# A change to a kernel

A Trainium2 kernel in raw Bass. Each change is traced through the code before it is run; then its result is given, and at the end why.

## The inputs

From the reference program:

~~~python
D_MODEL = 1024
BATCH = 1
SEQ = 1024
DEPTH = 2
Q_BLOCK = 128
NEG_INF = -1e30
MLA_HEADS = 8
MLA_Q_LORA = 256
MLA_KV_LORA = 128
MLA_NOPE_DIM = 64
MLA_ROPE_DIM = 32
MLA_V_DIM = 64
MLA_QK_DIM = MLA_NOPE_DIM + MLA_ROPE_DIM
ROPE_THETA = 10000.0
CONV_CHANNELS = 512
CONV_WIDTH = 31
MIX0_IN = MLA_Q_LORA + MLA_KV_LORA + MLA_ROPE_DIM + 2 * CONV_CHANNELS
MIX0_OUT = MLA_HEADS * MLA_V_DIM + CONV_CHANNELS
NSA_HEADS = 16
NSA_KV_GROUPS = 2
NSA_HEADS_PER_GROUP = NSA_HEADS // NSA_KV_GROUPS
NSA_HEAD_DIM = 64
NSA_KV_WIDTH = NSA_KV_GROUPS * NSA_HEAD_DIM
NSA_IN = NSA_HEADS * NSA_HEAD_DIM + 6 * NSA_KV_WIDTH + 3 * NSA_HEADS
CMP_BLOCK = 32
CMP_STRIDE = 16
CMP_HIDDEN = 128
SLC_BLOCK = 64
SLC_TOP_N = 8
WINDOW = 256
FORCE_SCORE = 1e4
MOE_GROUPS = 4
MOE_EXPERTS_PER_GROUP = 8
MOE_EXPERTS = MOE_GROUPS * MOE_EXPERTS_PER_GROUP
MOE_TOP_K = 2
MOE_HIDDEN = 256
MOE_ROW_BLOCK = 128
kernel_name = "hybrid_mla_conformer_nsa_hmoe"
~~~

The reference program's inputs, by name, type and shape:

~~~text
x: float32 [1, 1024, 1024]
positions: int32 [1, 1024]
norm_mix: float32 [2, 1024]
norm_ffn: float32 [2, 1024]
mix0_w_in: float32 [1, 1024, 1440]
mla_q_a_norm: float32 [1, 256]
mla_w_uq: float32 [1, 256, 768]
mla_kv_a_norm: float32 [1, 128]
mla_w_ukv: float32 [1, 128, 1024]
mla_q_norm: float32 [1, 96]
mla_k_norm: float32 [1, 96]
conv_dw_w: float32 [1, 31, 512]
conv_dw_b: float32 [1, 512]
conv_ln_g: float32 [1, 512]
conv_ln_b: float32 [1, 512]
mix0_w_out: float32 [1, 1024, 1024]
nsa_w_in: float32 [1, 1024, 1840]
nsa_q_norm: float32 [1, 64]
nsa_k_norm_cmp: float32 [1, 64]
nsa_k_norm_slc: float32 [1, 64]
nsa_k_norm_win: float32 [1, 64]
nsa_cmp_pe_k: float32 [1, 32, 64]
nsa_cmp_w1_k: float32 [1, 2048, 128]
nsa_cmp_w2_k: float32 [1, 128, 64]
nsa_cmp_pe_v: float32 [1, 32, 64]
nsa_cmp_w1_v: float32 [1, 2048, 128]
nsa_cmp_w2_v: float32 [1, 128, 64]
nsa_w_out: float32 [1, 1024, 1024]
moe_router_group: float32 [2, 1024, 4]
moe_router_group_b: float32 [2, 4]
moe_router_expert: float32 [2, 1024, 32]
moe_router_expert_b: float32 [2, 32]
moe_w_gate: float32 [2, 32, 1024, 256]
moe_w_up: float32 [2, 32, 1024, 256]
moe_w_down: float32 [2, 32, 256, 1024]
~~~

## The kernel

This version passes the check below. Parts that the changes do not touch are left out, as marked.

~~~python
from contextlib import ExitStack
import numpy as np
import concourse.bass as bass
from concourse import mybir
F32 = mybir.dt.float32
I32 = mybir.dt.int32
U32 = mybir.dt.uint32
ALU = mybir.AluOpType
ACT = mybir.ActivationFunctionType
X_AXIS = mybir.AxisListType.X
P = 128
SEQ = 1024
TILES = SEQ // P
# ... lines 14 to 16 left out
BANK = 512
# ... lines 18 to 27 left out
QK = NOPE + ROPE
# ... lines 29 to 47 left out
    def sem(self, name):
        s = self.stack.enter_context(self.nc.semaphore(f"{self.name}_{name}"))
        Phase.numbers.append(s.num)
        return s
# ... lines 52 to 54 left out
    for first, last in zip([n for n in numbers if n - 1 not in numbers], ends):
# ... lines 56 to 60 left out
        self.eng, self.sem, self.n = eng, sem, 0
    def link(self, ins):
        self.n += 1
        ins.then_inc(self.sem, 1)
        self.eng.wait_ge(self.sem, self.n)
def over(ap, shape):
    return ap.broadcast_to(list(shape))
SMALL_ROWS = TILES + 3 * (CONV // P) + LATENT // P
def load_first(sp, A, x_view, x_rows, x_here, gain, gain_here, taps_rows, small_rows, pos_rows, small_here, w_in, w_here):
# ... lines 70 to 79 left out
    for name in ("conv_dw_b", "conv_ln_g", "conv_ln_b", "mla_q_a_norm", "mla_kv_a_norm"):
        rows = A[name][0].rearrange("(c p) -> c p", p=P)
# ... lines 82 to 85 left out
def first_norm(nc, x_rows, x_here, gain, gain_here, ident, ones, h_cols, scratch, taps_rows, small_rows, pos_rows, small_here,
               taps, small_cols):
    with Phase(nc, "norm0") as ph:
# ... lines 89 to 101 left out
        with nc.Block() as block:
# ... lines 103 to 156 left out
            def _(dve):
# ... lines 158 to 162 left out
                def scale(t):
# ... lines 164 to 191 left out
PAD = TAPS - 1
PE_TAPS = 12
DVE_TAPS = TAPS - PE_TAPS
FIRST_TILES = CONV_TILES - 1
def conv_tap(dve, j, ct, gated, taps, bias, conv, tapped, done):
    to = conv[:, CONV_TILES, :] if j % 2 else conv[:, ct, :]
    shifted, w = gated[ct][:, j:j + SEQ], taps[:, ct, j:j + 1]
# ... lines 199 to 212 left out
def mix0_input(nc, h_cols, w_in, w_in_here, latents, lat_sum, conv, gated, taps, bias, pos, sin, cos, scratch, sig, ident, diag):
    HALVES = SEQ // BANK
    WIDTH = TILES * HALF
    with Phase(nc, "mix0in") as ph:
        freq = ph.sb("freq", [P, HALF])
        ang, turns, shifted = (scratch[:, i * WIDTH:(i + 1) * WIDTH].rearrange("p (t h) -> p t h", t=TILES) for i in range(3))
# ... lines 219 to 330 left out
def project_out(nc, name, layer, o_cols, w_view, x_rows, early_w, early_here, ident, logits, h_dram, x_kept, A, mask_room=None):
# ... lines 332 to 338 left out
    with Phase(nc, name) as ph:
# ... lines 340 to 362 left out
        with nc.Block() as block:
# ... lines 364 to 460 left out
            def _(dve):
# ... lines 462 to 476 left out
                def scale(t):
# ... lines 478 to 514 left out
def mla_inputs(nc, latents, lat_sum, q_cols, k_cols, v_rows, conv, gated, taps, conv_bias, conv_out_cols, ln_g, ln_b,
# ... lines 516 to 525 left out
    with Phase(nc, "mlain") as ph:
# ... lines 527 to 550 left out
        with nc.Block() as block:
# ... lines 552 to 646 left out
            def _(act):
                def scale_latent(t):
                    for p, (lo, hi) in enumerate(((0, Q_LORA), (Q_LORA, Q_LORA + KV_LORA))):
                        act.activation(latents[:, t, lo:hi], latents[:, t, lo:hi], ACT.Copy,
                                       scale=lat_rstd[:, p, t:t + 1]).then_inc(lat_ready, 1)
# ... lines 652 to 726 left out
            def _(dve):
# ... lines 728 to 737 left out
                def rotate(t):
# ... lines 739 to 741 left out
                    rows = qk[:, b]
                    dve.tensor_tensor(rows, rows, over(rstd[:, b, :].unsqueeze(2), (P, HEADS2, QK)), ALU.mult).then_inc(scaled, 1)
# ... lines 744 to 782 left out
                dve.tensor_scalar(lat_sum[:, 0, :], lat_sum[:, 0, :], 1.0 / Q_LORA, RMS_EPS, ALU.mult, ALU.add).then_inc(own, 1)
                dve.tensor_scalar(lat_sum[:, 1, :], lat_sum[:, 1, :], 1.0 / KV_LORA, RMS_EPS, ALU.mult, ALU.add).then_inc(own, 1)
                dve.wait_ge(own, 2)
                dve.reciprocal(lat_sum[:, :, :], lat_sum[:, :, :]).then_inc(own, 1)
# ... lines 787 to 818 left out
def attend(nc, name, steps, ident, loads=None, prepare=None, room=None):
    S = len(steps)
    BR = len(steps[0]["branches"])
    SUB = 2 * BR
    LAST = BR - 1
    AHEAD = 3 if BR == 1 else 4
    BUFS = AHEAD + 1
# ... lines 826 to 838 left out
    with Phase(nc, name) as ph:
# ... lines 840 to 843 left out
        top = ph.sb("top", [P, BUFS, SUB])
# ... lines 845 to 847 left out
        s_ps = [ph.ps(f"scores{h}", (P, 2 * BANK)) for h in range(2)]
        t_ps = [ph.ps(f"turn{i}") for i in range(TURNS)]
        o_ps = ph.ps("values")
        (scored, masked, bias_ready, exp_done, inv_ready, scaled, turned, copied_act, copied_dve, valued, added) = (
            ph.sem(n) for n in ("scored", "masked", "bias", "exp", "inv", "scaled", "turned", "copied_act",
# ... lines 853 to 858 left out
        def copy_group(eng, op, n, sem):
            s, r, lo, hi = flat[n]
            w = 2 * (hi - lo) * P
            eng.wait_ge(turned, n + 1)
            if n >= PT_BUFS:
                eng.wait_ge(valued, n - PT_BUFS + 1)
            op(turned_probs[n % PT_BUFS][:, 0:w], t_ps[n % TURNS][:, 0:w]).then_inc(sem, 1)
        with nc.Block() as block:
# ... lines 867 to 871 left out
            def _(pe):
# ... lines 873 to 877 left out
                def score(s, r):
# ... lines 879 to 888 left out
                    last.then_inc(scored, 1)
                def turn(n):
# ... lines 891 to 898 left out
                    last.then_inc(turned, 1)
                def value(n):
# ... lines 901 to 903 left out
                    if n == first[s] and s:
                        pe.wait_ge(added, s)
# ... lines 906 to 911 left out
                    last.then_inc(valued, 1)
# ... lines 913 to 964 left out
            def _(dve):
                def mask(s, i):
# ... lines 967 to 970 left out
                    dve.wait_ge(scored, BR * s + r + 1)
                    if s >= BUFS and i == 0:
                        dve.wait_ge(turned, first[s - BUFS + 1])
                    dve.tensor_tensor_reduce(part(s, r, h), scores_of(s, r, h), br["mask"], 1.0, -3e38, ALU.add, ALU.max,
                                             top[:, s % BUFS, i:i + 1]).then_inc(masked, 1)
                def biased(s, r):
                    dve.wait_ge(masked, SUB * s + 2 * (r + 1))
                    b, at = s % BUFS, slice(2 * r, 2 * r + 2)
                    if steps[s]["minus"] is None:
                        dve.tensor_scalar(bias[:, b, at], top[:, b, at], -steps[s]["scale"][0], None, ALU.mult).then_inc(bias_ready, 1)
                    else:
                        dve.tensor_tensor(bias[:, b, at], top[:, b, at], steps[s]["minus"], ALU.mult).then_inc(bias_ready, 1)
# ... lines 983 to 986 left out
                def add(s):
                    dve.wait_ge(valued, first[s + 1])
                    to = steps[s]["out"]
                    if steps[s]["add"]:
                        dve.tensor_tensor(to, o_ps[:, 0:P], to, ALU.add).then_inc(added, 1)
                    else:
                        dve.tensor_copy(to, o_ps[:, 0:P]).then_inc(added, 1)
# ... lines 994 to 1027 left out
def mla_attention(nc, q_cols, k_cols, v_rows, causal, o_cols, ident, rows_to_clear, loads):
    with Phase(nc, "mla") as ph:
        cleared = ph.sem("cleared")
        def clear_rows(sp, masked):
            for rows in rows_to_clear:
                for h in range(D // BANK):
                    sp.dma_start(rows[:, h * BANK:(h + 1) * BANK], causal[:, 0:BANK]).then_inc(cleared, 16)
            loads(sp, masked)
            sp.wait_ge(cleared, 16 * len(rows_to_clear) * (D // BANK))
        scale = QK ** -0.5
# ... lines 1038 to 1059 left out
CAP = P // 2
# ... lines 1061 to 1109 left out
def route(nc, name, logits, ident, ones, index, order, order_ready, gates, extra_end, turn_no,
          x_rows, y, loads):
    with Phase(nc, name) as ph:
# ... lines 1113 to 1171 left out
        (made, carry_made, own, exps_ready, exped, weighted, summed, ranked, token_hot_ready, gate_hot_ready, row_hot_ready, indexed) = (ph.sem(n) for n in (
            "made", "carry_made", "own", "exps_ready", "exped", "weighted", "summed", "ranked", "token_hot", "gate_hot", "row_hot", "indexed"))
        MADE = 11 + 2 * GROUPS
        with nc.Block() as block:
# ... lines 1176 to 1180 left out
            def _(pool):
# ... lines 1182 to 1205 left out
                pool.wait_ge(weighted, 1)
# ... lines 1207 to 1232 left out
            def _(act):
                act.wait_ge(exps_ready, 1)
                act.activation(parts[:, :, :], parts[:, :, :], ACT.Exp).then_inc(exped, 1)
                act.wait_ge(exps_ready, 2)
                act.activation(ratio[:, :], ratio[:, :], ACT.Exp).then_inc(exped, 1)
            @block.vector
            def _(dve):
# ... lines 1240 to 1270 left out
                dve.wait_ge(exped, 2)
# ... lines 1272 to 1276 left out
                dve.tensor_tensor(token_gates[:, 1, :], token_gates[:, 0, :], ratio[:, :], ALU.mult).then_inc(weighted, 1)
# ... lines 1278 to 1343 left out
def experts(nc, name, layer, w, w_here, ident, ones, index, order, order_ready, more, gates,
# ... lines 1345 to 1351 left out
    with Phase(nc, name) as ph:
# ... lines 1353 to 1360 left out
        own, more_ready = ph.sem("own"), ph.sem("more")
# ... lines 1362 to 1390 left out
        with nc.Block() as block:
# ... lines 1392 to 1451 left out
            def _(pe):
# ... lines 1453 to 1515 left out
                def down_pair(n):
                    y_taken(n)
                    for half in range(2):
                        for c in range(2):
                            for mine, s in enumerate(buffers(n)):
                                rows = slice(mine * CAP, (mine + 1) * CAP)
# ... lines 1522 to 1552 left out
            def _(act):
# ... lines 1554 to 1560 left out
                def weigh_y(n, b, gate):
                    act.wait_ge(down_done, n + (LEAD + 1))
                    act.activation(y[:, b, 0:BANK], y_ps[0][:, :], ACT.Copy, scale=gate).then_inc(y_act, 1)
# ... lines 1564 to 1656 left out
def take_unit(dve, source, pe_pair, cmp_pair, kind, half, copied):
    for g in range(KV_GROUPS):
        rows = slice(g * HD, (g + 1) * HD)
        for part in range(2):
# ... lines 1661 to 1664 left out
            dve.tensor_tensor(to.rearrange("p (n l) -> p n l", l=CMP_HALF), source[rows, skip:].rearrange("p (n l) -> p n l", l=CMP_HALF),
                              over(pe_pair[rows, kind, part, :].unsqueeze(1), (HD, n, CMP_HALF)), ALU.add).then_inc(copied, 1)
def second_norm(nc, x_rows, used, y_sent, gain_cols, gain_here, ident, h_cols, w_in, w_cmp_here,
                cmp_pair, pe_rows, pe_pair, pe_here, x_view, loads):
    HALF_TILES = TILES // 2
    with Phase(nc, "next") as ph:
# ... lines 1671 to 1678 left out
        whole, squared, own, mean_ready, rstd_ready, rows_ready, turned, copied, unit_done, unit_copied, pe_turned, pe_ready = (
            ph.sem(n) for n in ("whole", "squared", "own", "mean", "rstd", "rows", "turned", "copied", "unit_done", "unit_copied",
# ... lines 1681 to 1686 left out
        with nc.Block() as block:
# ... lines 1688 to 1697 left out
            def _(pe):
                def turn_rows(t):
                    pe.wait_ge(rows_ready, t + 1)
                    if t >= 3:
                        pe.wait_ge(copied, 2 * (t - 2))
# ... lines 1703 to 1705 left out
                    last.then_inc(turned, 1)
                def half_unit(kind, part):
                    if kind == 1 and part == 0:
                        pe.wait_ge(pe_ready, 1)
                    if kind == 0 and part == 0:
                        pe.wait_ge(w_cmp_here, 16)
                        pe.wait_ge(copied, 2 * HALF_TILES)
# ... lines 1713 to 1730 left out
                pe.wait_ge(copied, 2 * TILES)
                spin(pe, ident, turn[0], 22)
            @block.scalar
            def _(act):
# ... lines 1735 to 1739 left out
                def scale(t):
# ... lines 1741 to 1743 left out
                    if t >= 2:
                        act.wait_ge(turned, t - 1)
                    act.activation(h_rows[:, t % 2, :], x_rows[:, t, :], ACT.Copy, scale=rstd[:, t:t + 1]).then_inc(rows_ready, 1)
# ... lines 1747 to 1753 left out
            def _(dve):
                def statistic(t):
                    dve.wait_ge(squared, t + 1)
                    dve.tensor_scalar(mean[:, t:t + 1], total[:, t:t + 1], 1.0 / D, RMS_EPS, ALU.mult, ALU.add).then_inc(own, 1)
                    dve.wait_ge(own, t + 1)
                    dve.reciprocal(mean[:, t:t + 1], mean[:, t:t + 1]).then_inc(mean_ready, 1)
                def copy_tile(t):
                    dve.wait_ge(turned, t + 1)
                    if t == 0:
                        dve.wait_ge(gain_here, 16)
                    for half in range(2):
                        dve.tensor_tensor(columns(t, half), bank(t, half).rearrange("p (c n) -> p c n", c=4),
                                          over(gain_cols[:, 4 * half:4 * half + 4].unsqueeze(2), (P, 4, P)), ALU.mult
                                          ).then_inc(copied, 1)
# ... lines 1768 to 1781 left out
def moe(nc, layer, logits, more, ident, ones, h_dram, x_kept, y, spare_w, shared_w, pool_sems, A, load_next=None):
# ... lines 1783 to 1803 left out
NSA_HEADS = 16
PAIRS = NSA_HEADS // 2
KV_GROUPS = 2
GROUP_HEADS = NSA_HEADS // KV_GROUPS
HD = 64
# ... lines 1809 to 1815 left out
CMP_HALF = CMP_BLOCK // 2
N_CMP = (SEQ - CMP_BLOCK) // CMP_STRIDE + 1
# ... lines 1818 to 1822 left out
SLOPES = [float(np.float32(2.0 ** (-8.0 * (h + 1) / NSA_HEADS))) for h in range(NSA_HEADS)]
# ... lines 1824 to 1830 left out
    def link(self, ins):
        self.n += 1
        ins.then_inc(self.sem, 1)
        self.eng.wait_ge(self.sem, self.i * self.per_turn + self.n)
KC = Q_WIDTH
KS = Q_WIDTH + 2 * KV_WIDTH
def nsa_inputs(nc, h_cols, w_in, w_q_here, w_kv_here, q_cols, k_cols, v_rows, cmp_pair, pe_pair, w1, w2, cmp_gain, cmp_here, k_cmp_pair,
               v_cmp_pair, gates, head_gain, head_gain_here, ident):
    HEADS = NSA_HEADS + 2 * KV_GROUPS
# ... lines 1840 to 1843 left out
    with Phase(nc, "nsain") as ph:
        gain = ph.sb("gain", [P, NSA_HEADS, HD])
        rows = ph.sb("rows", [P, 2, HEADS, HD])
# ... lines 1847 to 1867 left out
        (gain_ready, cmp_done, cmp_copied, projected, copied, squared, reduced, own, rstd_ready, scaled,
         rows_ready, turned, out_act, out_dve) = (ph.sem(n) for n in (
             "gain", "cmp", "cmp_copied", "projected", "copied", "squared", "reduced", "own", "rstd",
             "scaled", "rows_ready", "turned", "out_act", "out_dve"))
        with nc.Block() as block:
            @block.gpsimd
            def _(pool):
                pool.wait_ge(hidden_done, 1)
                pool.memset(k_cmp_pair[:, :, :, :], 0.0).then_inc(zeroed, 1)
                pool.memset(v_cmp_pair[:, :, :, :], 0.0).then_inc(zeroed, 1)
            @block.tensor
            def _(pe):
# ... lines 1880 to 1889 left out
                def queries(t):
                    if t:
                        pe.wait_ge(copied, 4 * (t - 1) + 1)
# ... lines 1893 to 1896 left out
                def keys_and_gates(t):
                    if t:
                        pe.wait_ge(copied, 4 * (t - 1) + 3)
# ... lines 1900 to 1903 left out
                    if t:
                        pe.wait_ge(copied, 4 * t)
                    project(gate_ps[:, 0:NSA_IN - GATES], t, GATES, NSA_IN)
                def columns(t):
                    pe.wait_ge(rows_ready, 3 * t + 1)
                    for g in range(GR):
# ... lines 1910 to 1919 left out
                        last.then_inc(turned, 1)
# ... lines 1921 to 1958 left out
            def _(act):
                def take_squares(t, part):
                    if t:
                        act.wait_ge(reduced, 2 * (t - 1) + part + 1)
                    act.activation(square[:, PARTS[part], :], rows[:, t % 2, PARTS[part], :], ACT.Square).then_inc(squared, 1)
                def take_queries(t):
                    b = t % 2
                    act.wait_ge(projected, 4 * t + 2)
                    if t >= 2:
                        act.wait_ge(turned, GR * (t - 1))
                    act.activation(rows[:, b, 0:NSA_HEADS, :].rearrange("p h d -> p (h d)"), q_ps[:, :], ACT.Copy).then_inc(copied, 1)
                    act.wait_ge(copied, 4 * t + 1)
                    take_squares(t, 0)
                def take_keys_and_gates(t):
# ... lines 1973 to 1975 left out
                    act.activation(rows[:, b, NSA_HEADS:, :].rearrange("p (r h) d -> p r (h d)", r=2), kv[:, :, 0, :],
                                   ACT.Copy).then_inc(copied, 1)
                    act.activation(v_rows[:, t, :, :], kv[:, :, 1, :], ACT.Copy).then_inc(copied, 1)
                    act.wait_ge(copied, 4 * t + 2)
                    take_squares(t, 1)
                    act.wait_ge(projected, 4 * t + 4)
                    act.activation(gates[:, :, :, t].rearrange("p h r -> p r h"),
                                   gate_ps[:, 0:NSA_IN - GATES].rearrange("p (r h) -> p r h", r=BRANCHES),
                                   ACT.Copy).then_inc(copied, 1)
                def root(t, part):
                    act.wait_ge(own, 4 * t + 2 * (part + 1))
# ... lines 1987 to 1989 left out
                def columns(t):
                    for g in (0, 2):
                        act.wait_ge(turned, GR * t + g + 1)
                        act.activation(column_place(t, g), turn[g][:, :].rearrange("p (h n) -> p h n", h=4),
                                       ACT.Copy).then_inc(out_act, 1)
                def compress_sigmoid():
                    act.wait_ge(cubic_ready, 1)
                    act.activation(cube, cube, ACT.Sigmoid, scale=float(2 * np.sqrt(2 / np.pi))).then_inc(sig_ready, 1)
# ... lines 1998 to 2013 left out
            def _(dve):
                mine = Own(dve, own)
                def scale_gain():
                    dve.wait_ge(head_gain_here, 16 * 3)
                    for h in range(NSA_HEADS):
                        dve.tensor_scalar(gain[:, h, :], head_gain[:, 0, :], HD ** -0.5 / SLOPES[h], None, ALU.mult).then_inc(gain_ready, 1)
                def normalise(t, part):
# ... lines 2021 to 2025 left out
                    dve.tensor_reduce(total[:, heads], square[:, heads, :], X_AXIS, ALU.add).then_inc(reduced, 1)
# ... lines 2027 to 2033 left out
                def columns(t):
# ... lines 2035 to 2038 left out
                    dve.tensor_tensor(rows[:, b, 0:NSA_HEADS], rows[:, b, 0:NSA_HEADS], gain[:, :, :], ALU.mult).then_inc(rows_ready, 1)
                    normalise(t, 1)
                    for copy in range(2):
                        dve.tensor_tensor(twice[:, b, :, copy, :].rearrange("p (r g) d -> p r g d", r=2),
                                          rows[:, b, NSA_HEADS:].rearrange("p (r g) d -> p r g d", r=2),
                                          over(head_gain[:, 1:3, :].unsqueeze(2), (P, 2, KV_GROUPS, HD)), ALU.mult).then_inc(rows_ready, 1)
                    dve.wait_ge(turned, GR * t + 2)
# ... lines 2046 to 2066 left out
                def compress_scale(cmp_mine):
# ... lines 2068 to 2070 left out
                    for copy in range(2):
                        dve.tensor_tensor(twice_cmp[:, :, copy * HD:(copy + 1) * HD], k_groups, over(cmp_gain[:, :].unsqueeze(1), shape),
                                          ALU.mult).then_inc(keys_ready, 1)
                def compress_place():
                    dve.wait_ge(cmp_turned, 1)
                    for half in range(2):
                        part = slice(half * HD, (half + 1) * HD)
                        dve.tensor_copy(k_cmp_pair[part, :, half, 0:N_CMP], cmp_turn[part, :].rearrange(by_group, g=KV_GROUPS)[:, :, 0:N_CMP])
# ... lines 2079 to 2096 left out
def load_positions(eng, pe_rows, here, A):
    for k, kind in enumerate(("k", "v")):
        view = A[f"nsa_cmp_pe_{kind}"][0].rearrange("(h l) d -> l h d", h=2)
        for copy in range(2):
            eng.dma_start(pe_rows[:, k, :, copy * HD:(copy + 1) * HD], view).then_inc(here, 16)
COMPRESSION_LOADS = 7
def load_compression(eng, w1, w2, gain, here, A):
    for k, kind in enumerate(("k", "v")):
        w_view = A[f"nsa_cmp_w1_{kind}"][0].rearrange("(l d) n -> d l n", d=HD)
        for half in range(2):
            rows, ls = slice(half * HD, (half + 1) * HD), slice(half * CMP_HALF, (half + 1) * CMP_HALF)
            eng.dma_start(w1[rows, k], w_view[:, ls]).then_inc(here, 16)
# ... lines 2109 to 2114 left out
def small_masks(small):
    near_cmp, seen_cmp, fixed, free = (small[:, lo:lo + n] for lo, n in (
# ... lines 2117 to 2119 left out
    return near_cmp.rearrange(by_tile, t=TILES), seen_cmp, fixed.rearrange(by_tile, t=TILES), free.rearrange(by_tile, t=TILES)
class Masks:
    def __init__(self, ph, room, side, dram, A):
# ... lines 2123 to 2128 left out
        self.near_cmp, self.seen_cmp, self.fixed, self.free = small_masks(side[:, SLOPE_WIDTH:SLOPE_WIDTH + SMALL_WIDTH])
# ... lines 2130 to 2149 left out
    def distances(self, dve, t):
# ... lines 2151 to 2154 left out
        dve.tensor_scalar(self.near_cmp[:, t, :], self.key[:, ends][:, 0:N_CMP], self.query[:, t:t + 1], None,
# ... lines 2156 to 2165 left out
    def hide(self, pool):
        mine = Own(pool, self.pool_own)
# ... lines 2168 to 2170 left out
        for h in range(NSA_HEADS):
            pool.memset(self.slopes[:, h, 0:1], SLOPES[h])
            pool.memset(self.slopes[:, h, 1:2], -SLOPES[h])
# ... lines 2174 to 2178 left out
        mine.link(pool.memset(self.fixed[:, :, 0:1], FORCE_SCORE))
        pool.engine_nop().then_inc(self.fixed_set, 1)
        hide(self.seen_cmp, -(CMP_BLOCK - 1), [[-CMP_STRIDE, N_CMP]], 0.0)
        for t in range(TILES):
            pool.wait_ge(self.dist, 3 * (t + 1))
            at, width = causal_at(t), (t + 1) * P
            hide(self.near[:, at + width - P:at + width], 0, [[-1, P]], -BIG)
            first = max(t + 1 - WIN_BLOCKS, 0) * P
            hide(self.window[:, t, 0:width - first], t * P - first, [[-1, width - first]], -BIG)
            hide(self.window[:, t, 0:width - first], WINDOW - 1 - t * P + first, [[1, width - first]], -BIG, -1)
        hide(self.near_cmp, -(CMP_BLOCK - 1), [[P, TILES], [-CMP_STRIDE, N_CMP]], -BIG)
        pool.engine_nop().then_inc(self.pool_done, 1)
CHOSEN_EARLY = {5: (7, 3), 6: (6, 4)}
def leave_out(dve, g, t, near, chosen, left_out):
    at, n = causal_at(t), (t + 1) * P // SLC_BLOCK
    by_block = "p (j k) -> p j k"
    return dve.tensor_tensor(chosen[g][:, at:at + n * SLC_BLOCK].rearrange(by_block, j=n),
                             near[:, at:at + n * SLC_BLOCK].rearrange(by_block, j=n),
                             over(left_out[:, g, t, 0:n].unsqueeze(2), (P, n, SLC_BLOCK)), ALU.add)
def compressed(nc, q_cols, k_cmp_pair, v_cmp_pair, near_cmp, seen_cmp, fixed, free, slopes, small_here, near_here, gates, near, chosen,
               left_out, o_all, ident):
    W = N_CMP
# ... lines 2201 to 2206 stand in the diff
        p_gated = ph.sb("p_gated", [P, 2, TILES, 2, HD])
        p_cols = ph.sb("p_cols", [P, 2, TILES * P])
        p_sum = ph.sb("p_sum", [P, KV_GROUPS, TILES, PAD])
        top = ph.sb("top", [P, TILES, 2])
        bias = ph.sb("bias", [P, 2, TILES, 2])
        total = ph.sb("total", [P, 2, TILES, 2])
        weight = ph.sb("weight", [P, 2, TILES, 2])
        fours = ph.sb("fours", [P, TILES, PAD // 4])
        score = ph.sb("score", [P, TILES, N_SLC])
        best = ph.sb("best", [P, TILES, 8])
# ... lines 2217 to 2224 stand in the diff
            @block.gpsimd
            def _(pool):
                pool.memset(p_sum[:, :, :, :], 0.0).then_inc(cleared, 1)
                pool.memset(p_gated[:, :, :, :, :], 0.0).then_inc(cleared, 1)
                pool.wait_ge(cleared, 2)
                for i in range(PAIRS):
                    b, total_of = i % 2, p_sum[:, i // PER_GROUP_PAIRS, :, 1:W + 1]
                    pool.wait_ge(weighted, i + 1)
                    if i >= 2:
                        pool.wait_ge(turned, 2 * (i - 1))
                    pool.tensor_tensor(p_gated[:, b, :, :, 0:W], e[:, b, :, :, 0:W], over(weight[:, b].unsqueeze(3), SHAPE),
                                       ALU.mult).then_inc(gated, 1)
                    if i == PAIRS - 1:
                        break
                    pool.wait_ge(p_ready, i + 1)
                    for h in range(2):
                        if i or h:
                            pool.wait_ge(added, 2 * i + h)
# ... lines 2243 to 2254 stand in the diff
                    for half in range(2):
                        if i:
                            pe.wait_ge(copied, 2 * (i - 1) + half + 1)
                        for j in range(4):
                            last = pe.transpose(t_ps[half][:, j * P:(j + 1) * P],
                                                p_gated[:, i % 2, 4 * half + j, :, :].rearrange("p h w -> p (h w)"), ident[:, :])
                        last.then_inc(turned, 1)
                def values(i):
                    for half in range(2):
                        pe.wait_ge(copied, 2 * i + half + 1)
                        if i:
                            pe.wait_ge(out_ready, 2 * (i - 1) + half + 1)
                        pe.matmul(o_ps[half][:, :], v_cmp_pair[:, i // PER_GROUP_PAIRS].rearrange("p h d -> p (h d)"),
                                  p_cols[:, i % 2, half * BANK:(half + 1) * BANK], start=True, stop=True).then_inc(valued, 1)
                score_pair(0)
                score_pair(1)
                for i in range(PAIRS):
                    if i + 2 < PAIRS:
                        score_pair(i + 2)
                    if i:
                        values(i - 1)
                    turn_pair(i)
                values(PAIRS - 1)
# ... lines 2278 to 2331 stand in the diff
                    mine.link(dve.reciprocal(total[:, b], total[:, b]))
                    dve.tensor_tensor(weight[:, b], total[:, b], gates[:, 2 * i:2 * i + 2, 0, :].rearrange("p h t -> p t h"),
                                      ALU.mult).then_inc(weighted, 1)
                    if i >= 2:
                        dve.wait_ge(added, 2 * (i - 1))
                    dve.tensor_tensor(p[:, b, :, :, 0:W], rows, over(total[:, b].unsqueeze(3), SHAPE), ALU.mult).then_inc(p_ready, 1)
                def add_last():
                    i = PAIRS - 1
                    total_of = p_sum[:, i // PER_GROUP_PAIRS, :, 1:W + 1]
                    dve.wait_ge(p_ready, i + 1)
                    for h in range(2):
                        dve.wait_ge(added, 2 * i + h)
                        dve.tensor_tensor(total_of, total_of, p[:, i % 2, :, h, 0:W], ALU.add).then_inc(added, 1)
                def choose(g):
                    rest = left_out[:, g]
                    mine.link(dve.tensor_reduce(fours[:, :, :], p_sum[:, g].rearrange("p t (j n) -> p t j n", n=4), X_AXIS, ALU.add))
                    mine.link(dve.tensor_tensor(score[:, :, :], fours[:, :, 0:N_SLC], p_sum[:, g, :, 4:4 + 4 * (N_SLC - 1) + 1:4], ALU.add))
                    mine.link(dve.tensor_tensor(score[:, :, :], score[:, :, :], free[:, :, :], ALU.mult))
                    mine.link(dve.tensor_tensor(score[:, :, :], score[:, :, :], fixed[:, :, :], ALU.add))
                    for t in range(TILES):
                        dve.max(best[:, t, :], score[:, t, :]).then_inc(own, 1)
                    mine.n += TILES
                    dve.wait_ge(own, mine.n)
                    for t in range(TILES):
                        dve.match_replace(rest[:, t, :], best[:, t, :], score[:, t, :], -BIG).then_inc(own, 1)
                    mine.n += TILES
                    dve.wait_ge(own, mine.n)
# ... lines 2359 to 2370 stand in the diff
                        choose(0)
# ... lines 2372 to 2377 stand in the diff
def nsa_attention(nc, q_cols, k_cols, v_rows, near, chosen, left_out, window, slopes, gates, o_all, ident, loads, room):
    PER_GROUP_PAIRS = PAIRS // KV_GROUPS
    early = [t for ts in CHOSEN_EARLY.values() for t in ts]
    due = {i: (0, t) for i, t in enumerate(TILE_ORDER) if t not in early}
    spread = (PER_GROUP_PAIRS - 1) * TILES // TILES
    due.update({TILES + spread * i: (1, t) for i, t in enumerate(TILE_ORDER)})
    order = sorted(due)
    def choose_blocks(dve, s, prepared):
        if s in due:
            leave_out(dve, *due[s], near, chosen, left_out).then_inc(prepared, 1)
        if s in due and due[s][0] == 0:
            dve.wait_ge(prepared, order.index(s) + 1)
        if s == PER_GROUP_PAIRS * TILES:
            dve.wait_ge(prepared, len(order))
    halves = (slice(0, HD), slice(HD, 2 * HD))
    steps = []
    for pair in range(PAIRS):
        g = pair * KV_GROUPS // PAIRS
        mine = slice(g * HD, (g + 1) * HD)
        for t in TILE_ORDER:
            start = max(t + 1 - WIN_BLOCKS, 0)
            at = causal_at(t)
            steps.append(dict(
                q=[q_cols[rows, pair * SEQ + t * P:pair * SEQ + (t + 1) * P] for rows in halves],
                scale=(SLOPES[2 * pair], SLOPES[2 * pair + 1]), minus=slopes[:, 2 * pair:2 * pair + 2, 1],
                out=o_all[:, pair * SEQ + t * P:pair * SEQ + (t + 1) * P], add=True,
                branches=[
                    dict(blocks=t + 1, mask=chosen[g][:, at:at + (t + 1) * P],
                         gate=[gates[:, 2 * pair + h, 1, t:t + 1] for h in range(2)],
                         k=[lambda lo, hi, rows=rows, g=g: k_cols[rows, g, lo:hi] for rows in halves],
                         v=[lambda b, mine=mine: v_rows[:, b, 0, mine]] * 2),
                    dict(blocks=t + 1 - start, mask=window[:, t, 0:(t + 1 - start) * P],
                         gate=[gates[:, 2 * pair + h, 2, t:t + 1] for h in range(2)],
                         k=[lambda lo, hi, rows=rows, start=start, g=g: k_cols[rows, KV_GROUPS + g, start * P + lo:start * P + hi]
                            for rows in halves],
# ... lines 2413 to 2421 left out
def layer1(nc, A, arena, w_in_here, x_rows, used, y_sent, gates, logits, ident, h_dram, x_before, x_kept, mask_dram):
    q_cols = x_rows
    x_view = x_before[0:SEQ, :].rearrange("(t p) d -> p t d", p=P)
    w_out_view = A["nsa_w_out"][0].rearrange("(c p) n -> p c n", p=P)
    with Phase(nc, "layer1") as ph:
        k_cols = ph.sb("k_cols", [P, 2 * KV_GROUPS, SEQ])
        v_rows = ph.sb("v_rows", [P, TILES, 2, KV_WIDTH])
        o_all = ph.sb("o_all", [P, PAIRS * SEQ])
        pair_width = KV_GROUPS * 2 * HD
        k_cmp_pair, v_cmp_pair = (o_all[:, lo:lo + pair_width].rearrange("p (g h d) -> p g h d", g=KV_GROUPS, h=2)
                                  for lo in (PAIRS * SEQ - 2 * pair_width, PAIRS * SEQ - pair_width))
        cmp_width = 2 * KV_GROUPS * SEQ
        cmp_pair = o_all[:, 0:cmp_width].rearrange("p (k g n) -> p k g n", k=2, g=KV_GROUPS)
        w1 = o_all[:, cmp_width:].rearrange("p (k l n) -> p k l n", k=2, l=CMP_HALF)
        cmp_here, x_back, w_out_here, small_here, near_here, window_here = (
            ph.sem(n) for n in ("cmp_here", "x_back", "w_out_here", "small_here", "near_here", "window_here"))
        with Phase(nc, "l1b") as first:
# ... lines 2439 to 2443 left out
            w2 = first.sb("w2", [P, 2, HD])
            pe_pair = first.sb("pe_pair", [P, 2, 2, CMP_HALF])
            cmp_gain = first.sb("cmp_gain", [N_CMP, HD])
            head_gain = first.sb("head_gain", [P, 3, HD])
# ... lines 2448 to 2459 left out
            nsa_inputs(nc, h_cols, w_in, w_q_here, w_kv_here, q_cols, k_cols, v_rows, cmp_pair, pe_pair, w1, w2, cmp_gain, cmp_here,
                       k_cmp_pair, v_cmp_pair, gates, head_gain, head_gain_here, ident)
        with Phase(nc, "l1c") as mid:
# ... lines 2463 to 2468 left out
            q_flat = q_cols[:, :, :].rearrange("p c n -> p (c n)")
            with Phase(nc, "l1d") as inner:
                small = inner.sb("small", [P, SMALL_WIDTH])
                near_cmp, seen_cmp, fixed, free = small_masks(small)
                at = CAUSAL_WIDTH + WINDOW_WIDTH
                nc.sync.dma_start(small[:, :], mask_dram[:, at + SLOPE_WIDTH:]).then_inc(small_here, 16)
                nc.sync.dma_start(arena[:, len(SHARED_BUFS) * SHARED_SIZE + 4 * BANK:len(SHARED_BUFS) * SHARED_SIZE + 4 * BANK + SLOPE_WIDTH], mask_dram[:, at:at + SLOPE_WIDTH]).then_inc(small_here, 16)
                nc.sync.dma_start(near[:, :], mask_dram[:, 0:CAUSAL_WIDTH]).then_inc(near_here, 16)
                nc.sync.dma_start(window[:, :, :].rearrange("p t n -> p (t n)"), mask_dram[:, CAUSAL_WIDTH:at]).then_inc(window_here, 16)
                compressed(nc, q_flat, k_cmp_pair, v_cmp_pair, near_cmp, seen_cmp, fixed, free, slopes, small_here, near_here, gates, near,
                           (chosen, near), left_out, o_all, ident)
            w_out = chosen[:, 0:CHUNKS * BANK].rearrange("p (c n) -> p c n", c=CHUNKS)
            def loads(sp, masked):
                per_pair = 2 * 2 * TILES
                for pair in range(PAIRS):
                    sp.wait_ge(masked, per_pair * (pair + 1))
                    if pair == PAIRS // KV_GROUPS - 1:
# ... lines 2486 to 2489 left out
            nsa_attention(nc, q_flat, k_cols, v_rows, near, (chosen, near), left_out, window, slopes, gates, o_all, ident, loads,
                          arena[:, len(SHARED_BUFS) * SHARED_SIZE:len(SHARED_BUFS) * SHARED_SIZE + 4 * BANK])
            nc.vector.wait_ge(x_back, 16 * TILES)
            project_out(nc, "out1", 1, o_all[:, :].rearrange("p (c n) -> p c n", c=CHUNKS), w_out_view, x_rows, w_out, w_out_here,
                        ident, logits, h_dram, x_kept, A)
def layer0(nc, A, x_rows, logits, ident, ones, rows_to_clear, h_dram, x_kept, mask_dram):
    q_cols = x_rows
    x_view = A["x"].rearrange("b (t p) d -> p (b t) d", p=P)
    with Phase(nc, "layer0") as ph:
# ... lines 2499 to 2507 left out
        with Phase(nc, "l0a") as inner:
            conv = inner.sb("conv", [P, CONV_TILES + 1, SEQ])
            gated_last = inner.sb("gated_last", [P, PAD + SEQ])
            gated = [v_flat[:, ct * (PAD + SEQ):(ct + 1) * (PAD + SEQ)] for ct in range(FIRST_TILES)] + [gated_last]
# ... lines 2512 to 2525 left out
            small_here, mla_here = inner.sem("small_here"), inner.sem("mla_here")
# ... lines 2527 to 2565 left out
        ident = ph.sb("ident", [P, P])
# ... lines 2567 to 2603 left out
~~~

## The check

Each version is built for the chip and then run in the instruction-level simulator with its race detector on. The run must end, and the outputs must be finite and agree with the reference within bounds. A version can fail by a data race, a semaphore race, a deadlock, NaN or inf, wrong values, a read of memory that it has not written, or a refusal by the build. The simulator fills memory that was never written with NaN and refuses most reads of bytes that still belong to an earlier tile.

## Change 1, to the kernel above

~~~diff
--- before.py
+++ after.py
@@ -2201,6 +2201,7 @@
     PAD = 68
     SHAPE = (P, TILES, 2, W)
     PER_GROUP_PAIRS = PAIRS // KV_GROUPS
+    EXPS = 2 * TILES
     with Phase(nc, "cmpatt") as ph:
         e = ph.sb("e", [P, 2, TILES, 2, HD])
         p = ph.sb("p", [P, 2, TILES, 2, HD])
@@ -2217,8 +2218,8 @@
         s_ps = [ph.ps(f"s_ps{i}", (P, 2 * BANK)) for i in range(2)]
         t_ps = [ph.ps(f"t_ps{i}") for i in range(2)]
         o_ps = [ph.ps(f"o_ps{i}") for i in range(2)]
-        (cleared, scored, taken, own, shifted, exped, weighted, p_ready, gated, added, turned, copied, valued, out_ready) = (
-            ph.sem(n) for n in ("cleared", "scored", "taken", "own", "shifted", "exped", "weighted", "p_ready", "gated",
+        (cleared, scored, own, peaked, exped, weighted, p_ready, gated, added, turned, copied, valued, out_ready) = (
+            ph.sem(n) for n in ("cleared", "scored", "own", "peaked", "exped", "weighted", "p_ready", "gated",
                                 "added", "turned", "copied", "valued", "out_ready"))
         gates_ready = ph.sem("gates_ready")
         with nc.Block() as block:
@@ -2243,12 +2244,20 @@
                         pool.tensor_tensor(total_of, total_of, p[:, b, :, h, 0:W], ALU.add).then_inc(added, 1)
             @block.tensor
             def _(pe):
+                def add_in_place(i, half, rows, start):
+                    grid = s_ps[i % 2][:, half * BANK:(half + 1) * BANK].rearrange("p (t h w) -> p t h w", t=TILES // 2, h=2)
+                    return pe.matmul(grid[:, :, :, 0:W], ident[:, :], over(rows, (P, TILES // 2, 2, W)), start=start, stop=not start)
                 def score_pair(i):
+                    if i == 0:
+                        pe.wait_ge(small_here, 32)
                     if i >= 2:
-                        pe.wait_ge(taken, i - 1)
-                    for t in range(TILES):
-                        last = pe.matmul(s_ps[i % 2][:, t * P:(t + 1) * P], q_cols[:, i * SEQ + t * P:i * SEQ + (t + 1) * P],
-                                         k_cmp_pair[:, i // PER_GROUP_PAIRS].rearrange("p h c -> p (h c)"), start=True, stop=True)
+                        pe.wait_ge(exped, EXPS * (i - 1))
+                    for half in range(2):
+                        add_in_place(i, half, near_cmp[:, 4 * half:4 * half + 4, :].unsqueeze(2), True)
+                        for t in range(4 * half, 4 * half + 4):
+                            last = pe.matmul(s_ps[i % 2][:, t * P:(t + 1) * P].rearrange("p (h w) -> p h w", h=2)[:, :, 0:W],
+                                             q_cols[:, i * SEQ + t * P:i * SEQ + (t + 1) * P],
+                                             k_cmp_pair[:, i // PER_GROUP_PAIRS, :, 0:W], start=False, stop=t % 4 == 3)
                     last.then_inc(scored, 1)
                 def turn_pair(i):
                     pe.wait_ge(gated, i + 1)
@@ -2278,54 +2287,52 @@
             @block.scalar
             def _(act):
                 def exps(i):
-                    act.wait_ge(shifted, i + 1)
+                    act.wait_ge(peaked, i + 1)
                     if i >= 2:
+                        act.wait_ge(gated, i - 1)
                         act.wait_ge(p_ready, i - 1)
                     for t in range(TILES):
                         for h in range(2):
-                            act.activation(e[:, i % 2, t, h, 0:W], e[:, i % 2, t, h, 0:W], ACT.Exp, scale=SLOPES[2 * i + h],
+                            act.activation(e[:, i % 2, t, h, 0:W], s_ps[i % 2][:, (2 * t + h) * HD:(2 * t + h) * HD + W], ACT.Exp, scale=SLOPES[2 * i + h],
                                            bias=bias[:, i % 2, t, h:h + 1], accum_out=total[:, i % 2, t, h:h + 1]).then_inc(exped, 1)
-                def outputs(i):
-                    for half in range(2):
-                        act.wait_ge(valued, 2 * i + half + 1)
-                        act.activation(o_all[:, i * SEQ + half * BANK:i * SEQ + (half + 1) * BANK], o_ps[half][:, :],
-                                       ACT.Copy).then_inc(out_ready, 1)
                 flat = gates[:, :, :, :].rearrange("p h r t -> p (h r t)")
                 act.activation(flat, flat, ACT.Sigmoid).then_inc(gates_ready, 1)
                 exps(0)
                 for i in range(PAIRS):
                     if i + 1 < PAIRS:
                         exps(i + 1)
-                    if i:
-                        outputs(i - 1)
                     for half in range(2):
                         act.wait_ge(turned, 2 * i + half + 1)
                         if i >= 2:
                             act.wait_ge(valued, 2 * (i - 2) + half + 1)
                         act.activation(p_cols[:, i % 2, half * BANK:(half + 1) * BANK], t_ps[half][:, :], ACT.Copy).then_inc(copied, 1)
-                outputs(PAIRS - 1)
+                for half in range(2):
+                    i = PAIRS - 1
+                    act.wait_ge(valued, 2 * i + half + 1)
+                    act.activation(o_all[:, i * SEQ + half * BANK:i * SEQ + (half + 1) * BANK], o_ps[half][:, :],
+                                   ACT.Copy).then_inc(out_ready, 1)
             @block.vector
             def _(dve):
                 mine = Own(dve, own)
-                def shift(i):
+                def peak(i):
                     b = i % 2
-                    rows = e[:, b, :, :, 0:W]
                     dve.wait_ge(scored, i + 1)
+                    if i:
+                        dve.wait_ge(peaked, i)
+                    mine.link(dve.tensor_reduce(top[:, :, :], s_ps[b][:, :].rearrange("p (t h w) -> p t h w", t=TILES, h=2)[:, :, :, 0:W],
+                                                X_AXIS, ALU.max))
                     if i >= 2:
-                        dve.wait_ge(gated, i - 1)
-                        dve.wait_ge(p_ready, i - 1)
-                    dve.tensor_tensor(rows, s_ps[b][:, :].rearrange("p (t h w) -> p t h w", t=TILES, h=2)[:, :, :, 0:W],
-                                      over(near_cmp[:, :, :].unsqueeze(2), SHAPE), ALU.add).then_inc(taken, 1)
-                    dve.wait_ge(taken, i + 1)
-                    mine.link(dve.tensor_reduce(top[:, :, :], rows, X_AXIS, ALU.max))
-                    if i >= 2:
-                        dve.wait_ge(exped, 2 * TILES * (i - 1))
+                        dve.wait_ge(exped, EXPS * (i - 1))
                     dve.tensor_tensor(bias[:, b], top[:, :, :], over(slopes[:, 2 * i:2 * i + 2, 1].unsqueeze(1), (P, TILES, 2)),
-                                      ALU.mult).then_inc(shifted, 1)
+                                      ALU.mult).then_inc(peaked, 1)
+                def outputs(i):
+                    for half in range(2):
+                        dve.wait_ge(valued, 2 * i + half + 1)
+                        dve.tensor_copy(o_all[:, i * SEQ + half * BANK:i * SEQ + (half + 1) * BANK], o_ps[half][:, :]).then_inc(out_ready, 1)
                 def normalise(i):
                     b = i % 2
                     rows = e[:, b, :, :, 0:W]
-                    dve.wait_ge(exped, 2 * TILES * (i + 1))
+                    dve.wait_ge(exped, EXPS * (i + 1))
                     mine.link(dve.tensor_tensor(e[:, b, 0, :, 0:W], e[:, b, 0, :, 0:W], over(seen_cmp[:, :].unsqueeze(1), (P, 2, W)), ALU.mult))
                     mine.link(dve.tensor_reduce(total[:, b, 0, :], e[:, b, 0, :, 0:W], X_AXIS, ALU.add))
                     mine.link(dve.tensor_scalar(total[:, b], total[:, b], 1e-20, None, ALU.max))
@@ -2359,12 +2366,14 @@
                     mine.link(dve.tensor_tensor(rest[:, :, :], rest[:, :, :], score[:, :, :], ALU.is_equal))
                     mine.link(dve.tensor_scalar(rest[:, :, :], rest[:, :, :], -BIG, None, ALU.mult))
                 dve.wait_ge(small_here, 32)
-                shift(0)
+                peak(0)
                 for i in range(PAIRS):
                     if i + 1 < PAIRS:
-                        shift(i + 1)
+                        peak(i + 1)
                     if i == 0:
                         dve.wait_ge(gates_ready, 1)
+                    if i >= 2:
+                        outputs(i - 2)
                     normalise(i)
                     if i == PER_GROUP_PAIRS:
                         dve.wait_ge(added, 2 * PER_GROUP_PAIRS)
@@ -2372,6 +2381,7 @@
                         dve.wait_ge(near_here, 16)
                     for t in CHOSEN_EARLY.get(i, ()):
                         mine.link(leave_out(dve, 0, t, near, chosen, left_out))
+                outputs(PAIRS - 2)
                 add_last()
                 dve.wait_ge(added, 2 * PAIRS)
                 choose(1)
~~~

### Trace

1. The hunks in order.
- `EXPS = 2 * TILES`, which is 16.
- Semaphores `taken` and `shifted` go; `peaked` comes.
- PE: `add_in_place` puts the `near_cmp` mask into `s_ps` through `ident`. `score_pair` waits on `small_here` and `exped`, and accumulates into 63-wide groups.
- ACT: `exps` reads `s_ps` and writes `e`, with a new `gated` wait. `outputs` leaves ACT except for pair 7.
- DVE: `shift` becomes `peak`, reducing PSUM into `top`. `outputs(i)` on DVE copies `o_ps` to `o_all` for pairs 0 to 6 and increments `out_ready`.
- DVE loop: `outputs(i - 2)` goes before `normalise(i)`, and `outputs(PAIRS - 2)` follows the loop.

2. Shapes of the mask matmul. `N_CMP` is (1024-32)/16+1 = 63, so W = 63. One half is 512 columns, viewed as (4, 2, 64), and the output takes 4*2*63 = 504 columns, inside one bank. The moving operand is `near_cmp[:, 4*half:4*half+4, :].unsqueeze(2)` broadcast to (128, 4, 2, 63), in SBUF, with partitions in dim 0. `ident` is 128x128, so the result is the mask itself. Shapes agree.

3. Does accumulation start correctly? Per half, the mask matmul has `start=True`, then four score matmuls have `start=False`, with `stop=t % 4 == 3`. The Trainium skill's PSUM page says that the first matmul clears the bits of the whole bank and that a later one adds where the bit is set. Each score matmul covers two 63-column runs at t*128, exactly columns that the mask matmul set. Halves 0 and 1 are separate banks. Column 63 of each run is unwritten, and the readers `[:, :, :, 0:W]` and `HD + W` slices skip it. This closes.

4. Who writes `near_cmp` before PE reads it? Two DMAs each add 16 to `small_here`, and PE waits for 32 at i = 0, which is the full count of both. DVE keeps its own wait for `slopes`. Closed.

5. Reuse of `s_ps`. At i = 2, PE waits `exped` >= 16, all exps of pair 0. At i = 7 it waits 96, pairs 0 to 5. The DVE reduce of pair i-2 also reads the bank, but its `mine.link` finishes before the bias op increments `peaked`, and ACT waits `peaked` before its exps. Both readers are therefore covered. While ACT reads `s_ps[0]` for pair i, DVE may read only `s_ps[1]` for pair i+1; `peak(i + 2)` needs `scored` i+3, which needs the exps of pair i. No bank conflict follows.

6. `top`, `bias`, `e`, `total`. `top` is rewritten after `peaked` >= i, so the previous bias op has read it. `bias[:, b]` is rewritten after `exped` >= 16*(i-1), so the exps of i-2 have read it. `e[:, b]` is rewritten after `gated` >= i-1 and `p_ready` >= i-1; these are the pool read and the DVE read of pair i-2. The last readers of `total` are the weight op, which precedes `gated` through `weighted`, and the p op. `weight[:, b]` used to be guarded by the DVE wait on `gated`; now `gated` reaches DVE through ACT's wait and then `exped` >= 16*(i+1). Closed.

7. Could the values change? The old sum was score plus mask in `e`; the new one is mask plus score in PSUM, fp32 in both. The exp keeps scale `SLOPES` and the same bias formula. The ACT input is PSUM, which ScalarE may read, and the output is SBUF. No difference beyond rounding shows.

8. Can the DVE loop deadlock? Take i = 2: DVE has run `peak(3)`, then `outputs(0)` waits `valued` 1 and 2. `peak(3)` needs `score_pair(3)`, which waits `exped` 32, the exps of pair 1; ACT does these after `peaked` 2. `values(0)` is issued in PE iteration 1 after `score_pair(3)`, and needs `copied` 1 and 2, which ACT issues in iteration 0 after `exps(1)`. `turn_pair(0)` needs `gated` 1, fed by `normalise(0)`, already issued. At i = 7, `outputs(5)` needs `values(5)`, in PE iteration 6, whose `copied` 11 and 12 need `gated` 6, from `normalise(5)`. No cycle.

9. Does an output write destroy a live operand? `k_cmp_pair` and `v_cmp_pair` lie in the last 512 columns of `o_all`, which pair 7 half 1 overwrites. That write is on ACT after `valued` 16, the last PE read. Closed.

10. `out_ready` now has two incrementing engines. DVE gives 14: pair 6 halves 0 and 1 are the 13th and 14th. ACT gives pair 7's two. PE waits `out_ready, 2 * (i - 1) + half + 1`: for `values(7)` these are 13 and 14. Can ACT's increment arrive before DVE's 14th?

11. Following it. DVE finishes `outputs(6)` half 0: `out_ready` = 13. PE passes 13 and runs the matmul of pair 7 half 0 into `o_ps[0]`, giving `valued` 15. ACT's remaining wait is `act.wait_ge(valued, 2 * i + half + 1)` = 15; `copied` 15 and 16 are its own earlier work. ACT copies `o_ps[0]` and increments `out_ready`. Meanwhile DVE's copy of `o_ps[1]` for pair 6 waits only for `valued` 14, already met. Nothing makes ACT's increment wait for that copy.

12. So PE's wait for 14 before writing `o_ps[1]` can be met by DVE's pair 6 half 1 or by ACT's pair 7 half 0. In the second case PE overwrites `o_ps[1]` while DVE reads it. The usual timing favours DVE, whose copy follows immediately while the other path takes a matmul and an ACT copy; that is timing, not an ordering. The architecture page of the Trainium skill says that engines run in parallel and synchronise only through semaphores.

13. Does the same mixing occur earlier? For pairs 0 to 6 only DVE increments, and ACT's first increment needs `valued` 15, so waits up to 13 are safe. `added` is shared by pool and DVE, but each increment waits for the preceding count, so it is ordered. `exped`, `peaked` and `copied` each have one incrementing engine.

14. Weighing. Mask accumulation, bank reuse and buffer guards close, and no deadlock shows. The one fault is the last `out_ready` wait, whose count of 14 can be made up by unordered increments from DVE and ACT. The data race on `o_ps[1]` is only its consequence under an unlikely timing; the ambiguous wait exists on every schedule. The forecast is a semaphore race at `values(7)`, half 1, with some chance that the detector accepts the order actually run.

Verdict before the run: it fails with a semaphore race (chance of passing: 17 in 100).

### Result

The version failed with a semaphore race.

~~~text
SemaphoreRace: Activation (I-9511) increments semaphore 187:cmpatt_out_ready from 14 to 15 and is not ordered after PE (I-9314)'s wait for it >= 14, which can be met by DVE (I-9724) (incremented it to 14) and also by this update: on hardware the wait may pass after either.
~~~

## Trying a fix

Step 12 found this. PE (I-9314) waits for `out_ready` 14 before `values(7)` half 1; DVE (I-9724) supplies the 14th increment, and Activation (I-9511), pair 7 half 0, the unordered 15th. ACT must observe DVE's 14 before adding.

~~~diff
--- before.py
+++ after.py
@@ -2310,4 +2310,5 @@
                     i = PAIRS - 1
                     act.wait_ge(valued, 2 * i + half + 1)
+                    act.wait_ge(out_ready, 2 * i + half)
                     act.activation(o_all[:, i * SEQ + half * BANK:i * SEQ + (half + 1) * BANK], o_ps[half][:, :],
                                    ACT.Copy).then_inc(out_ready, 1)
~~~

ACT now waits for 14, which only DVE can supply, before its first increment, and for 15, its own count, before the second. Every increment thus follows those that PE counted. The new risk is deadlock, but `outputs(6)` needs only `valued` 14, and PE reaches that without pair 7's output. `added` already has such waits in the pool and `add_last`. A fault hidden behind this message remains possible, yet the other guards close, so passing is likely. Chance of passing: 88 in 100.

The patched version passed the check.

The run confirms, in the simulator only and not on a chip, that the ordering of ACT's closing copies lets the version pass. This cures the fault. It gives up the overlap of ACT's pair 7 half 0 copy with DVE's pair 6 half 1 copy. "ACT must observe DVE's 14 before adding" is too strong: ordering the increment after PE's wait would also serve. The half 1 wait for 15 is not needed.

## Why change 1 failed

An increment that a wait for at least a count did not count is safe if it is ordered after the wait, or after the increments that the wait counted; ACT's pair 7 half 0 increment was ordered after neither. Before the change, ACT alone incremented `out_ready`, in order.

On a chip, if ACT's increment came first, PE could write `o_ps[1]` before or while DVE reads it. The Trainium skill's PSUM page gives a collision error and wrong read data for an overlap. That timing is unlikely and was not run.

The trace in hindsight. The forecast was right, and steps 10 to 12 decided it. Step 13 also holds: every line of `compressed` is printed in the listing or the diff, and there `exped` and `copied` are incremented by ACT alone and `peaked` by DVE alone.

The result settles the doubt in step 14 whether the detector would accept the order actually run: it does not. The patched version's pass supports, for the simulator, the mask accumulation, the buffer guards and the absence of deadlock in steps 2 to 9.

To carry over. When more than one engine increments a semaphore, check for each wait on it that every increment which the wait does not count is ordered after the wait or after the increments that it counts.
